# A change to a kernel

A Trainium2 kernel in Tile. Each change is traced through the code before it is run; then its result is given, and at the end why.

## The inputs

From the reference program:

~~~python
D_MODEL = 2048
BATCH = 1
SEQ = 256
DEPTH = 1
DEC_BATCH = 8
DEC_SEQ = 4
PAST_LEN = 2048
PAGE_SIZE = 128
MIX_WIDTH = D_MODEL
GLA_WIDTH = MIX_WIDTH // 2
HGRN_WIDTH = MIX_WIDTH - GLA_WIDTH
GLA_HEADS = 4
GLA_DK = GLA_WIDTH // 2 // GLA_HEADS
GLA_DV = GLA_WIDTH // GLA_HEADS
GLA_RANK = 16
GLA_TAU = 16.0
HGRN_EXPAND = 128
HGRN_HEADS = HGRN_WIDTH // HGRN_EXPAND
HGRN_DI = HGRN_WIDTH // HGRN_HEADS
D_FF = ((8 * D_MODEL // 3 + 255) // 256) * 256
CHUNK = 64
EPS = 1e-6
IN_SIZES = (GLA_HEADS * GLA_DK,
            GLA_HEADS * GLA_DK,
            GLA_WIDTH,
            GLA_RANK,
            GLA_WIDTH,
            HGRN_HEADS * HGRN_EXPAND,
            HGRN_HEADS * HGRN_EXPAND,
            HGRN_WIDTH,
            HGRN_WIDTH)
IN_WIDTH = sum(IN_SIZES)
kernel_name = "hymba_gla_hgrn2_macaron_step"
_drawn_inputs = setup_inputs
def setup_inputs(seed: int = 0) -> dict:
    key = jax.random.key(seed)
    ks = jax.random.split(key, 16)
    f32 = jnp.float32
    def nrm(k, shape, scale):
        return jax.random.normal(k, shape, f32) * scale
    return {
        "x_prompt": nrm(ks[0], (BATCH, SEQ, D_MODEL), 1.0),
        "x_sample": nrm(ks[1], (DEC_BATCH, DEC_SEQ, D_MODEL), 1.0),
        "state_gla": nrm(ks[2], (DEPTH, DEC_BATCH, GLA_HEADS, GLA_DK, GLA_DV), 1.0),
        "state_hgrn": nrm(ks[3], (DEPTH, DEC_BATCH, HGRN_HEADS, HGRN_EXPAND, HGRN_DI), 1.0),
        "norm_gains": 1.0 + nrm(ks[4], (DEPTH, 6, D_MODEL), 0.02),
        "ffn1_w_in": nrm(ks[5], (DEPTH, D_MODEL, 2 * D_FF), D_MODEL ** -0.5),
        "ffn1_w_out": nrm(ks[6], (DEPTH, D_FF, D_MODEL), D_FF ** -0.5),
        "ffn2_w_in": nrm(ks[7], (DEPTH, D_MODEL, 2 * D_FF), D_MODEL ** -0.5),
        "ffn2_w_out": nrm(ks[8], (DEPTH, D_FF, D_MODEL), D_FF ** -0.5),
        "mix_w_in": nrm(ks[9], (DEPTH, D_MODEL, IN_WIDTH), D_MODEL ** -0.5),
        "gla_w_gate_up": nrm(ks[10], (DEPTH, GLA_RANK, GLA_HEADS * GLA_DK), GLA_RANK ** -0.5),
        "gla_b_gate": nrm(ks[11], (DEPTH, GLA_HEADS * GLA_DK), 0.01),
        "gla_norm": 1.0 + nrm(ks[12], (DEPTH, GLA_DV), 0.02),
        "hgrn_gamma": nrm(ks[13], (DEPTH, HGRN_HEADS * HGRN_EXPAND), 0.1),
        "hgrn_norm": 1.0 + nrm(ks[14], (DEPTH, HGRN_DI), 0.02),
        "mix_w_out": nrm(ks[15], (DEPTH, MIX_WIDTH, D_MODEL), MIX_WIDTH ** -0.5),
    }
def setup_inputs(seed=0):
    import zlib
    import numpy as np
    out = dict(_drawn_inputs(seed))
    spreads = {}
    factors = {'gla_b_gate': 8.0, 'gla_norm': 5.893, 'hgrn_norm': 5.808}
    for name, (base, spread) in spreads.items():
        noise = np.random.default_rng([zlib.crc32(name.encode()), seed]).standard_normal(out[name].shape)
        drawn = base * np.exp(spread * noise) if base else spread * noise
        out[name] = __import__('jax').numpy.asarray(drawn.astype(out[name].dtype))
    for name, factor in factors.items():
        out[name] = (out[name] * factor).astype(out[name].dtype)
    return out
~~~

## The kernel

This version passes the check below. Parts that the changes do not touch are left out, as marked.

~~~python
import math
from contextlib import ExitStack
import concourse.bass as bass
import concourse.tile as tile
from concourse import mybir
from concourse.masks import make_identity
from concourse._compat import with_exitstack
F32 = mybir.dt.float32
F32R = mybir.dt.float32r
U8 = mybir.dt.uint8
AF = mybir.ActivationFunctionType
ALU = mybir.AluOpType
PSUM = bass.MemoryType.PSUM
P = 128
TP = 256
TS = 32
T = TP + TS
NB = 8
ST = 4
D = 2048
KT = D // P
DFF = 5632
CH = 512
NCH = DFF // CH
EPS = 1e-6
LEVELS = 8
QSCALE = 128.0 ** -0.5
RAW_BUFS = 3
# ... lines 29 to 34 stand in the diff
        self.srcs, self.raws, self.parts = [], {}, {}
        self.loaded = self.split = self.used = 0
        self.extra, self.extra_units = None, ()
        self.behind = None
    def begin_extra(self, pool, units):
        self.extra, self.extra_units = pool, units
    def add(self, src):
        self.srcs.append(src)
    def load(self):
        i, src = self.loaded, self.srcs[self.loaded]
# ... lines 45 to 53 left out
    def fill(self):
# ... lines 55 to 57 left out
        for _ in self.pieces(1):
# ... lines 59 to 76 left out
    def ahead(self, most=99):
# ... lines 78 to 82 left out
        self.fill()
        while self.split < len(self.srcs) and self.room() and most:
            self.part()
            self.fill()
            most -= 1
    def next(self):
        if self.used >= self.split:
            self.ahead()
# ... lines 91 to 102 stand in the diff
    hlp = ctx.enter_context(tc.tile_pool(name="hlp", bufs=HL_BUFS))
    mmp = ctx.enter_context(tc.tile_pool(name="mmp", bufs=5, space=PSUM))
    aux = ctx.enter_context(tc.tile_pool(name="aux", bufs=3, space=PSUM))
    sqp = ctx.enter_context(tc.tile_pool(name="sqp", bufs=2))
    colp = ctx.enter_context(tc.tile_pool(name="colp", bufs=2))
    tables = {AF.Exp: "natural_log_exp_and_others", AF.Ln: "natural_log_exp_and_others",
# ... lines 109 to 119 left out
    def act(out, in_, func, **kw):
        act_set(func)
        ins = S.activation(out, in_, func, **kw).ins
        order(ins, cur["load"])
        cur["users"].append(ins)
        return ins
    def mmtile(name):
        return mmp.tile([P, 512], F32, name=name, tag="mm")
    def auxtile(name):
        return aux.tile([P, 512], F32, name=name, tag="aux")
    W = Weights(tc, rawp, hlp)
    def block_units(w, col, k0, nk, width=512):
# ... lines 132 to 165 left out
    for col in (2064, 2576, 6160, 6672):
# ... lines 167 to 171 left out
    ident = const.tile([P, P], F32, name="ident")
# ... lines 173 to 175 left out
    epst = const.tile([P, 1], F32, name="epst")
# ... lines 177 to 180 left out
    lb = const.tile([P, 8], F32, name="lb")
    omlb = const.tile([P, 8], F32, name="omlb")
    AHEAD = 4
# ... lines 184 to 190 left out
    rp = xpool.tile([P, T], F32, name="rp")
    acc = xpool.tile([P, T], F32, name="acc")
# ... lines 193 to 219 left out
    tp = auxtile("tp_prm")
# ... lines 221 to 224 left out
        tp = auxtile(f"tp_x{k}")
# ... lines 226 to 245 left out
        tp = auxtile("tp_prm2")
# ... lines 247 to 252 left out
        V.tensor_tensor(lb, gam, gam, op=ALU.max)
        V.tensor_tensor(lb, gam, lb, op=ALU.subtract)
        act(lb, lb, AF.Exp)
        V.reciprocal(omlb, lb)
        V.tensor_tensor(omlb, lb, omlb, op=ALU.mult)
        V.tensor_tensor(lb, omlb, omlb, op=ALU.subtract)
        V.tensor_scalar(omlb, lb, -1.0, 1.0, op0=ALU.mult, op1=ALU.add)
    def sq_add(src, k, pool=0, late=KT, n=KT):
        sq = acc if k == 0 else sqp.tile([P, T], F32, name="sq", tag="sq")
# ... lines 262 to 278 left out
        ps = auxtile(name)
# ... lines 280 to 285 left out
        ms = auxtile(name)
# ... lines 287 to 346 left out
        rc, fill.mean = mean_cols(auxtile(name), parts, 0, 3, True)
# ... lines 348 to 362 left out
        fill.go = go
# ... lines 364 to 367 left out
        ps = [mmtile(f"{name}_{f}") for f in range(nf)]
# ... lines 369 to 402 left out
    def ffn(tag, gcol, gnext, pn, before, fill=None):
        final = gnext is None
        border = []
        with ExitStack() as pools:
# ... lines 407 to 414 left out
                    def run():
                        V.tensor_tensor(g, g, rt, op=ALU.mult)
                        act(g, g, AF.Silu)
# ... lines 418 to 444 left out
            def last_pool():
                zp = pools.enter_context(tc.tile_pool(name="last", bufs=1, side="right", reuse_waits="tile"))
# ... lines 447 to 458 left out
            def do_out(c, n):
# ... lines 460 to 467 left out
                for o in range(4):
                    def ev(f, ps):
# ... lines 470 to 474 left out
                        if end:
                            m = KT - 1 if final else KT - 2
                            sq = sq_add(y[k], k, 0, m - 1, m)
# ... lines 478 to 514 left out
    def finish(last, rest, zt, xt):
        (zT, zS, _), (xT, xS, _) = zt, xt
        ms = auxtile("postf")
        rc, _ = mean_cols(ms, [[sq[:, t * P:(t + 1) * P] for t in range(2)] for sq in (acc, last)], 0, 2, True)
        four = []
        for sq in (acc, last):
# ... lines 521 to 524 left out
        rcs, _ = mean_cols(ms, four, 2, 3, False)
        def add(z, x, t):
            V.scalar_tensor_tensor(z, z, rc[:, t:t + 1] if t < 2 else rcs, x, op0=ALU.mult, op1=ALU.add)
        for s in range(4):
            c = slice(s * 512, (s + 1) * 512)
            rest(s)
            if s == 3:
                add(zS, xS, 2)
                for q in range(4):
                    nc.sync.dma_start(y_sample[:, :, q * 512:(q + 1) * 512].rearrange("b t c -> (b t) c"),
                                      zS[q * TS:(q + 1) * TS, :])
            for t in range(2):
                add(zT[:, t, c], xT[:, t, c], t)
                nc.sync.dma_start(y_prompt[0, t * P:(t + 1) * P, c], zT[:, t, c])
    def mixer(pn, border):
        with ExitStack() as mx:
            gp = mx.enter_context(tc.tile_pool(name="gp", bufs=2))
            cst = mx.enter_context(tc.tile_pool(name="cst", bufs=1))
            tmp = mx.enter_context(tc.tile_pool(name="tmp", bufs=2))
            sp = []
            def scan_pool():
                border.pools.close()
                sp.append(mx.enter_context(tc.tile_pool(name="scan", bufs=2, side="right", reuse_waits="tile")))
# ... lines 548 to 554 stand in the diff
            hgain = cst.tile([P, 3], F32, name="hgain")
            sel = cst.tile([P, TS], F32, name="sel")
# ... lines 557 to 571 stand in the diff
                for t in (*its, *vs32):
                    G.memset(t, 0.0)
                for g in range(2):
                    for i in range(2):
                        G.dma_start(aw[g][16 * i:16 * i + 16, 0:256], gla_up[0][:, 256 * g:256 * g + 256])
                G.memset(ahl[:, 32 * KT:].bitcast(F32), 0.0)
                av = ahl[:, 0:32 * KT].rearrange("p (k c) -> p k c", c=32)
                S.activation(av[:, :, 0:16], araw, AF.Copy)
# ... lines 580 to 589 stand in the diff
                    S.activation(ones[dv], onesD, AF.Copy, scale=float(D // dv))
            pn.late.append(setup)
            def halves(t, h, right):
                v = t[:, :, 0:T if h <= 2 else TP].rearrange("p a (n two k) -> p a n two k", two=2, k=h)
                return v[:, :, :, 1 if right else 0, :]
            def group_tiles(nm):
                return {n: gp.tile([P, 2, T], F32, name=f"{n}_{nm}", tag=n) for n in ("q", "k", "f")}
            def by_token(tp, src, src3):
                for t in range(2):
                    PE.transpose(tp[:, t * P:(t + 1) * P], src[:, t * P:(t + 1) * P], ident)
                PE.transpose(tp[0:96, TP:TP + P], src3, ident)
            def stack(dst, tp, low):
                S.activation(dst, tp[0:96, TP:TP + P], AF.Copy)
                r = slice(low, low + TS)
                V.tensor_tensor(dst[r, :], tp[r, TP:TP + P], dst[r, :].bitcast(F32), op=ALU.subtract)
            def vtiles(nm):
                vs32.append(vs32.pop(0))
                return (gp.tile([P, 2, 512], F32, name=f"V{nm}", tag="V"), vs32[-1],
                        gp.tile([96, 512], F32R, name=f"Vs{nm}", tag="Vs"))
            turns = []
            def ev_v(Vt, V32, Vs, y0=8):
                def ev(f, ps):
                    vt = y[y0 + f]
# ... lines 613 to 616 left out
                    def turn():
                        tp = auxtile("tp_v")
                        by_token(tp, vt, v3.rearrange("p n t -> p (n t)"))
                        c = slice(f * P, (f + 1) * P)
                        S.activation(Vt[:, 0:2, c], tp[:, 0:TP].rearrange("p (t c) -> p t c", c=P), AF.Copy)
                        S.activation(V32[0:TS, c], tp[0:TS, TP:TP + P], AF.Copy)
                        stack(Vs[:, c], tp, TS)
                    turns.append(turn)
                return ev
            def log_sigmoid(out, z):
                e = tmp.tile([P, T], F32, name="ls", tag="ls")
                S.activation(e, z, AF.Abs)
# ... lines 629 to 634 stand in the diff
                nv = dv // P
                nb = 512 // dv
                Q = sp[0].tile([P, 2, T], F32, name="Q", tag="Q", bufs=1)
                fs, c = [d["f"]], 0
                F = sp[0].tile([P, 2, 278], F32, name="F", tag="F", bufs=1)
                for n in (144, 72, 32, 16, 8, 4, 2):
                    fs.append(F[:, :, c:c + n])
                    c += n
                X = rp[:, 0:2 * P].rearrange("p (a c) -> p a c", c=P)
                loads = [(a, b0) for a in range(2) for b0 in range(0, NB, nb)]
                states = {}
                def load_state():
                    if loads:
                        a, b0 = loads.pop(0)
                        t = sp[0].tile([P, nb, dv], F32, name="s0", tag="s0", bufs=5)
                        nc.sync.dma_start(t, s0[b0:b0 + nb, a].rearrange("b p v -> p b v"))
                        states[a, b0] = t
                def own():
                    ps = auxtile("sc_d")
                    for i in range(2):
                        for a in range(2):
                            c = (i * 2 + a) * P
                            PE.matmul(ps[:, c:c + P], k[:, a, i * P:(i + 1) * P], q[:, a, i * P:(i + 1) * P],
                                      start=c == 0, stop=True, skip_group_check=True)
                    return ps
                def own_put(ps):
                    V.copy_predicated(Dflat, mk[:, 448:576].unsqueeze(1).broadcast_to([P, 4, P]),
                                      ps.rearrange("p (a c) -> p a c", c=P))
# ... lines 663 to 749 left out
                def key_t(a):
                    tp = auxtile("tp_k")
                    by_token(tp, k[:, a, :], K3[:, a].rearrange("p n t -> p (n t)"))
                    return tp
                def key_e(a, tp):
                    kd = sp[0].tile([P, 2, P], F32, name="kd", tag="kd")
                    ks = sp[0].tile([96, P], F32R, name="ks", tag="ks")
                    V.tensor_copy(kd, tp[:, 0:TP].rearrange("p (t c) -> p t c", c=P))
                    stack(ks, tp, 2 * TS)
                    kds[a] = kd, ks
                def apart(a, b0):
                    src = kds[a][1] if gla else Vs[:, a * P:(a + 1) * P]
                    bd = sp[0].tile([96, nb, P], F32R, name="bd", tag="bd")
                    V.tensor_tensor(bd, src.bitcast(F32).unsqueeze(1).broadcast_to([96, nb, P]),
                                    bmask[:, b0:b0 + nb].unsqueeze(2).broadcast_to([96, nb, P]), op=ALU.mult)
                    bds[a, b0] = bd
                def out(a):
                    vc = Vt[:, :, a * dv:(a + 1) * dv]
                    po, ss = auxtile("o"), auxtile("os")
                    for j in range(nv):
                        vj = vc[:, :, j * P:(j + 1) * P]
                        c0, c1, c2 = j * TP, j * TP + P, (j + 1) * TP
                        PE.matmul(po[:, c0:c1], vj[:, 0, :], Dg[:, 0, a, :], start=j == 0, stop=True, skip_group_check=True)
                        PE.matmul(po[:, c1:c2], vj[:, 0, :], X[:, a, :], start=False, stop=False, skip_group_check=True)
                        PE.matmul(po[:, c1:c2], vj[:, 1, :], Dg[:, 1, a, :], start=False, stop=True, skip_group_check=True)
                        c0 = TP + j * TS
                        PE.matmul(ss[:, c0:c0 + TS], V32[:, a * dv + j * P:a * dv + (j + 1) * P], Ds[:, a, :],
                                  start=j == 0, stop=False, skip_group_check=True)
                    pos[a] = po, ss
                def final(a):
                    kd, vc = kds[a][0], Vt[:, :, a * dv:(a + 1) * dv]
                    ps = auxtile("st")
                    for t in range(2):
                        PE.matmul(ps[:, 0:dv], kd[:, t, :], vc[:, t, :], start=t == 0, stop=t == 1)
                    st = tmp.tile([P, dv], F32, name="st", tag="st")
                    S.activation(st, ps[:, 0:dv], AF.Copy)
                    G.dma_start(sp_out[a], st)
# ... lines 787 to 796 left out
                def sample(a, b0):
                    s = states.pop((a, b0))
                    ks, bd = kds[a][1], bds.pop((a, b0))
                    ps = auxtile("sn")
# ... lines 801 to 817 left out
                def inter_a(a):
                    ss = pos[a][1]
                    it = its[0]
# ... lines 821 to 823 left out
                def inter_b(a):
                    for j in range(nv):
                        c0 = TP + j * TS
                        PE.matmul(pos[a][1][:, c0:c0 + TS], its[0][:, j * P:(j + 1) * P], sel, start=False, stop=True,
                                  skip_group_check=True)
                def norm_a(a):
                    for j in range(nv):
                        yt = y[ytile0 + a * nv + j]
                        S.activation(yt[:, 0:TP], pos[a][0][:, j * TP:(j + 1) * TP], AF.Copy)
                        S.activation(yt[:, TP:T], pos[a][1][:, TP + j * TS:TP + (j + 1) * TS], AF.Copy)
                        sq = sqp.tile([P, T], F32, name="hsq", tag="sq")
                        S.activation(sq, yt, AF.Square)
                        if j == 1:
                            V.tensor_tensor(sq, sq, sqs[a], op=ALU.add)
                        sqs[a] = sq
                    h = sqp.tile([P, T], F32R, name="nh", tag="pn")
                    l = sqp.tile([P, T], F32R, name="nl", tag="pn")
                    S.activation(h, sqs[a], AF.Copy)
                    V.tensor_tensor(l, sqs[a], h.bitcast(F32), op=ALU.subtract)
                    sqs[a] = h, l
                def norm_b(a):
                    mss[a] = auxtile("hms")
# ... lines 846 to 862 stand in the diff
                out(0)
                key_e(0, tp)
                apart(0, 0)
                yield
                for a in range(2):
                    for b0 in range(0, NB, nb):
                        if b0 + nb < NB:
                            apart(a, b0 + nb)
                            halve(a, b0 + nb)
                        if b0 == 0:
                            final(a)
                        sample(a, b0)
                        if a == 0 and b0 == nb:
                            tp = key_t(1)
                        yield
                        if a == 0 and b0 == nb:
                            key_e(1, tp)
                    if a == 0:
                        apart(1, 0)
                        halve(1, 0)
                    inter_a(a)
                    yield
                    inter_b(a)
                    norm_a(a)
                    later.append([lambda: None, lambda: None, lambda a=a: norm_b(a), lambda a=a: norm_c(a)])
# ... lines 888 to 893 stand in the diff
                due = list(later)
                if turns and k != 0:
                    turns.pop(0)()
                step(k)
                for f in due:
                    f.pop(0)()
                    if not f:
                        later.remove(f)
            def step(k):
                if k is not None and gens and gens[0][2] and k < SCAN_LAG:
# ... lines 904 to 913 left out
            def ev_gla(d, first):
                def ev(f, ps):
                    dst = d["q"][:, f, :] if f < 2 else d["k"][:, f - 2, :]
                    scale = QSCALE if f < 2 else 1.0
# ... lines 918 to 923 left out
            def a_lr():
                ps = mmtile("a_lr")
                for k in range(KT):
                    for i, m in enumerate(xrhs(k)):
                        PE.matmul(ps[:, 0:T], ahl[:, 32 * k:32 * k + P], m, start=k + i == 0, stop=k + i == KT)
                V.tensor_tensor(alr[0:32, :], ps[0:32, 0:T], rt[0:32, :], op=ALU.mult)
            def gla_decay(d, g):
                for f in range(2):
                    a = 2 * g + f
                    zp = auxtile("zp")
# ... lines 934 to 941 stand in the diff
                    ls = tmp.tile([P, T], F32, name="lsg", tag="lsg")
                    V.tensor_tensor(z, ps, rt, op=ALU.mult)
                    log_sigmoid(ls, z)
                    if f >= 2:
                        act(ls, ls, AF.Exp)
                        V.scalar_tensor_tensor(d["q"][:, f - 2, :], z, QSCALE, ls, op0=ALU.mult, op1=ALU.mult)
                        return
                    hd = 2 * g + f
                    V.tensor_tensor(z, ls, z, op=ALU.subtract)
# ... lines 951 to 957 stand in the diff
                block(f"qk{g}", KT, xrhs, ev_gla(d, g == 0), tick=tick if g else pn.tick0, most=99 if g else 1,
                      fill=None if g else border.fill)
                if g == 0:
                    scan_pool()
                vt = vtiles(f"g{g}")
                if g == 0:
                    block("v0", KT, xrhs, ev_v(*vt), tick=pn.tick1)
                    lower_bounds()
                    a_lr()
                    gla_decay(d, g)
# ... lines 968 to 974 stand in the diff
                if kind == "hi":
                    written(g)
                    vts[g] = vtiles(f"h{g}")
                    block(f"hi{g}", KT, xrhs, ev_v(*vts[g], 8 + 4 * g), tick=tick)
                else:
                    written(g)
                    ds[g] = group_tiles(f"h{g}")
                    block(f"hfq{g}", KT, xrhs, ev_hgrn(ds[g], g), tick=tick)
                for j in list(ds):
# ... lines 984 to 990 stand in the diff
                def ev(f, ps):
                    t = 4 * n + f
                    z = tmp.tile([P, T], F32, name="z", tag="z")
                    V.tensor_tensor(z, ps, rt, op=ALU.mult)
                    if n < 2:
                        s = tmp.tile([P, T], F32, name="lsg", tag="lsg")
                        log_sigmoid(s, z)
                        act(s, s, AF.Exp)
                        V.tensor_tensor(y[t], y[t], z, op=ALU.mult)
# ... lines 1000 to 1004 left out
            def split_y(t):
                S.activation(xh[t], y[t], AF.Copy)
                V.tensor_tensor(xl[t], y[t], xh[t].bitcast(F32), op=ALU.subtract)
            def tick_silu(k):
                if k == 13:
                    written(9)
                    act_set(AF.Silu)
                else:
                    tick(k)
# ... lines 1014 to 1023 stand in the diff
        border.fill.old()
        for o in range(4):
            def ev(f, ps):
                k = 4 * o + f
                S.activation(y[k], ps, AF.Copy)
                sq = sq_add(y[k], k, 0, KT - 2, KT - 2)
                border.fill.new(k)
                if k >= KT - 2:
                    lasts.append(sq)
            block(f"mo{o}", KT, xrhs, ev, tail=2 if o == 3 else 1, hold=o == 3)
        return post_norm(lambda k: gain(3, k), 4, lasts, "postm", border.fill), border
    class Border:
        def __init__(self, n, gains, gnext):
            self.pools = ExitStack()
            W.begin_extra(self.pools.enter_context(tc.tile_pool(name=f"hx{gnext}", bufs=2, side="right")), wider(n))
            self.fill = Fill(self.pools.enter_context(tc.tile_pool(name=f"fl{gnext}", bufs=1, side="right")),
                             f"fill{gnext}", gains, gnext)
    pn = PreNorm("pre1", x_tile, AHEAD)
# ... lines 1042 to 1059 left out
def kernel(**inputs):
# ... lines 1061 to 1066 left out
    arrays, args = {}, []
    for name in _INS + ["masks"]:
        a = _masks() if name == "masks" else _np.ascontiguousarray(inputs[name])
        arrays[f"in_{name}_dram"] = a
        args.append(nc.dram_tensor(f"in_{name}_dram", a.shape, _mybir.dt.from_np(a.dtype), kind="ExternalInput").ap())
    for i, shape in enumerate(_OUTS):
        args.append(nc.dram_tensor(f"out_{i}_dram", shape, _mybir.dt.float32, kind="ExternalOutput").ap())
# ... lines 1074 to 1077 left out
~~~

## The check

Each version is built for the chip and then run in the instruction-level simulator with its race detector on. The run must end, and the outputs must be finite and agree with the reference within bounds. A version can fail by a data race, a semaphore race, a deadlock, NaN or inf, wrong values, a read of memory that it has not written, or a refusal by the build. The simulator fills memory that was never written with NaN and refuses most reads of bytes that still belong to an earlier tile. Tile gives a tile its slot at its first write; tiles of one tag take their slots in the order in which the code first writes them, while other ready work may be reordered; a deadlock over slots is found when the kernel is built. The race detector takes semaphore waits and drains, with what follows from them, as order. Queue order serves between TensorE's matmuls and transposes, except in the row-tile case below; on another engine it does not order a compute instruction's write after an earlier compute instruction's read, whatever the distance. It also counts as data races, when nothing orders them, two engines on one PSUM bank and 32-partition quadrant, reads included; two matmuls from different row tiles of one tiling mode into one bank and quadrant; and two Pool instructions in which different Q7 cores both read or both write the same 16 partitions, the cores being counted from each operand's start partition. A wait on an engine's compute instruction covers its earlier compute instructions. Most reads of SBUF or PSUM bytes last written under another tensor's name are refused, padding included.

## Change 1, to the kernel above

~~~diff
--- before.py
+++ after.py
@@ -29,6 +29,7 @@
 HL_BUFS = 4
 SCAN_LAG = 4
 X_EARLY = 12
+SPAN = 60.0
 class Weights:
     def __init__(self, tc, rawp, hlp):
         self.tc, self.nc, self.rawp, self.hlp = tc, tc.nc, rawp, hlp
@@ -91,12 +92,22 @@
         p = self.parts.pop(self.used)
         self.used += 1
         return p
+def trunk_kernel(tc, *args):
+    with tc.tile_pool(name="guard", bufs=1) as pool:
+        span = pool.tile([P, 2, 12], F32, name="span")
+        over = pool.tile([1, 1], mybir.dt.int32, name="over")
+        trunk(tc, *args, (span, over))
+        again = tc.nc.values_load(over[0:1, 0:1], min_val=0, max_val=1)
+        with tc.If(again > 0, preferred_fallthrough_block=False):
+            trunk(tc, *args, None)
 @with_exitstack
-def trunk_kernel(ctx, tc, x_prompt, x_sample, state_gla, state_hgrn, norm_gains, f1_in, f1_out, f2_in, f2_out,
-                 mix_in, gla_up, gla_b, gla_norm, hgrn_gamma, hgrn_norm, mix_out, masks,
-                 y_prompt, y_sample, sgp, shp, sgs, shs):
+def trunk(ctx, tc, x_prompt, x_sample, state_gla, state_hgrn, norm_gains, f1_in, f1_out, f2_in, f2_out,
+          mix_in, gla_up, gla_b, gla_norm, hgrn_gamma, hgrn_norm, mix_out, masks,
+          y_prompt, y_sample, sgp, shp, sgs, shs, guard):
     nc = tc.nc
     V, S, G, PE = nc.vector, nc.scalar, nc.gpsimd, nc.tensor
+    blockwise = guard is not None
+    span, over = guard or (None, None)
     const = ctx.enter_context(tc.tile_pool(name="const", bufs=1))
     xpool = ctx.enter_context(tc.tile_pool(name="xpool", bufs=1))
     rawp = ctx.enter_context(tc.tile_pool(name="rawp", bufs=RAW_BUFS))
@@ -548,7 +559,10 @@
                 its.append(sp[0].tile([P, 256], F32, name="it", bufs=1))
                 for i in range(2):
                     vs32.append(sp[0].tile([P, 512], F32, name=f"vs{i}", bufs=1))
-                    qm.append(sp[0].tile([P, 9 * 64], F32R, name=f"qm{i}", bufs=1))
+                    if not blockwise:
+                        qm.append(sp[0].tile([P, 9 * 64], F32R, name=f"qm{i}", bufs=1))
+                if blockwise:
+                    qm.append(sp[0].tile([P, 2, 9 * TS], F32, name="qm", bufs=1))
             ones = {dv: cst.tile([P, P], F32R, name=f"ones{dv}") for dv in (256, 128)}
             mk = cst.tile([P, 576], U8, name="mk")
             bmask = cst.tile([96, NB], F32, name="bmask")
@@ -557,15 +571,45 @@
             its, vs32, qm = [], [], []
             aw, alr = y[KT - 2:], y[KT - 3]
             ahl = gp.tile([P, 32 * KT + 96], F32R, name="ahl", tag="V")
-            Dg = cst.tile([P, 2, 2, P], F32, name="Dg")
             Ds = cst.tile([P, 2, TS], F32, name="Ds")
-            Dflat = Dg.rearrange("p i a c -> p (i a) c")
+            if blockwise:
+                Dg = cst.tile([P, 2, 3 * P], F32, name="Dg")
+                tri = cst.tile([P, 3 * P], U8, name="tri")
+                tri64 = cst.tile([P, P], U8, name="tri64")
+                tri4 = cst.tile([TS, TS], U8, name="tri4")
+                resets = [cst.tile([P, T], F32, name=f"reset{i}") for i in range(2)]
+            else:
+                Dg = cst.tile([P, 2, 2, P], F32, name="Dg")
+                Dflat = Dg.rearrange("p i a c -> p (i a) c")
+            def block_masks():
+                m = sp[0].tile([P, 3 * P], F32, name="mf", tag="Qv", bufs=1)
+                G.memset(m, 1.0)
+                for c in (0, 2 * P):
+                    G.affine_select(m[:, c:c + P], m[:, c:c + P], pattern=[[1, P]], compare_op=ALU.is_ge, fill=0.0,
+                                    base=0, channel_multiplier=-1)
+                G.tensor_copy(tri, m)
+                G.memset(m[0:64, 64:P], 0.0)
+                G.tensor_copy(tri64, m[:, 0:P])
+                m4 = m[0:TS, P:P + TS].rearrange("p (b t) -> p b t", t=ST)
+                G.affine_select(m4, m4, pattern=[[-ST, NB], [0, ST]], compare_op=ALU.is_ge, fill=0.0, base=0,
+                                channel_multiplier=1)
+                G.affine_select(m4, m4, pattern=[[ST, NB], [1, ST]], compare_op=ALU.is_ge, fill=0.0, base=0,
+                                channel_multiplier=-1)
+                G.tensor_copy(tri4, m[0:TS, P:P + TS])
+                for r, b in zip(resets, (TP, 64)):
+                    G.memset(r, 1.0)
+                    G.memset(r[:, 0:TP:b], 0.0)
+                    G.memset(r[:, TP:T:ST], 0.0)
+                G.memset(span, 0.0)
             def setup():
-                mi32 = sp[0].tile([P, 576], mybir.dt.int32, name="mi32", tag="Q", bufs=1)
+                if blockwise:
+                    block_masks()
+                else:
+                    mi32 = sp[0].tile([P, 576], mybir.dt.int32, name="mi32", tag="Q", bufs=1)
+                    G.dma_start(mi32, masks[:, 0:576])
                 bm32 = tmp.tile([96, NB], mybir.dt.int32, name="bm32", tag="qs")
                 araw = tmp.tile([P, KT, 16], F32, name="araw", tag="ls")
                 S.dma_start(araw, mi[:, 2048:2064].rearrange("(k p) c -> p k c", p=P))
-                G.dma_start(mi32, masks[:, 0:576])
                 G.dma_start(bm32, masks[0:96, 576:584])
                 for t in (*aw, alr):
                     G.memset(t, 0.0)
@@ -580,10 +624,14 @@
                 V.tensor_tensor(av[:, :, 16:32], araw, av[:, :, 0:16].bitcast(F32), op=ALU.subtract)
                 G.memset(Dg, 0.0)
                 G.memset(Ds, 0.0)
-                G.tensor_copy(mk, mi32)
-                for a in range(2):
-                    G.memset(qm[a].bitcast(F32), 0.0)
+                if not blockwise:
+                    G.tensor_copy(mk, mi32)
+                for t in qm:
+                    G.memset(t.bitcast(F32) if t.dtype == F32R else t, 0.0)
                 V.tensor_tensor(sel, ident[:, 0:TS], ident[:, TS:2 * TS], op=ALU.add)
+                if blockwise:
+                    for i in (2, 3):
+                        V.tensor_tensor(sel, sel, ident[:, i * TS:(i + 1) * TS], op=ALU.add)
                 G.tensor_copy(bmask, bm32)
                 V.tensor_scalar(hgain, prm[:, 108:111], -0.5, None, op0=ALU.mult)
                 for dv in (256, 128):
@@ -629,6 +677,17 @@
                 act(e, e, AF.Exp, scale=-1.0)
                 act(e, e, AF.Ln, bias=1.0)
                 V.scalar_tensor_tensor(out, z, 0.0, e, op0=ALU.min, op1=ALU.subtract)
+            def head_norm(ms, yts, gla):
+                r0 = tmp.tile([P, T], F32, name="r0", tag="lsg")
+                r1 = tmp.tile([P, T], F32, name="r1", tag="ls")
+                act(r0, ms[:, 0:T], AF.Ln, bias=epst)
+                act(r0, r0, AF.Exp, scale=-0.5)
+                S.activation(r1, r0, AF.Square)
+                V.scalar_tensor_tensor(r1, ms[:, 0:T], EPS, r1, op0=ALU.add, op1=ALU.mult)
+                V.scalar_tensor_tensor(r1, r1, -3.0, r0, op0=ALU.add, op1=ALU.mult)
+                for j, yt in enumerate(yts):
+                    V.scalar_tensor_tensor(yt, yt, hgain[:, j:j + 1] if gla else hgain[:, 2:3], r1,
+                                           op0=ALU.mult, op1=ALU.mult)
             def scan(d, Vt, V32, Vs, gla, ytile0, s0, sp_out, ss_out):
                 q, k = d["q"], d["k"]
                 dv = 256 if gla else 128
@@ -846,17 +905,7 @@
                     for j in range(2):
                         PE.matmul(mss[a][:, 0:T], ones[dv], sqs[a][j], start=j == 0, stop=j == 1)
                 def norm_c(a):
-                    r0 = tmp.tile([P, T], F32, name="r0", tag="lsg")
-                    r1 = tmp.tile([P, T], F32, name="r1", tag="ls")
-                    act(r0, mss[a][:, 0:T], AF.Ln, bias=epst)
-                    act(r0, r0, AF.Exp, scale=-0.5)
-                    S.activation(r1, r0, AF.Square)
-                    V.scalar_tensor_tensor(r1, mss[a][:, 0:T], EPS, r1, op0=ALU.add, op1=ALU.mult)
-                    V.scalar_tensor_tensor(r1, r1, -3.0, r0, op0=ALU.add, op1=ALU.mult)
-                    for j in range(nv):
-                        yt = y[ytile0 + a * nv + j]
-                        V.scalar_tensor_tensor(yt, yt, hgain[:, j:j + 1] if gla else hgain[:, 2:3], r1,
-                                               op0=ALU.mult, op1=ALU.mult)
+                    head_norm(mss[a], [y[ytile0 + a * nv + j] for j in range(nv)], gla)
                 tp = key_t(0)
                 halve(0, 0)
                 yield
@@ -888,6 +937,257 @@
                     yield
                     if a == 0:
                         out(1)
+                        yield
+            def block_scan(d, Vt, V32, Vs, gla, ytile0, s0, sp_out, ss_out):
+                q, k, f = d["q"], d["k"], d["f"]
+                dv = 256 if gla else 128
+                nv, nb = dv // P, 512 // dv
+                B = TP if gla else 64
+                n = TP // B
+                unit = 1.0 / 16.0 if gla else 1.0
+                nt = NB // nb
+                loads = [(a, b0) for a in range(2) for b0 in range(0, NB, nb)]
+                states = {}
+                def load_state(m=1):
+                    for _ in range(min(m, len(loads))):
+                        a, b0 = loads.pop(0)
+                        t = sp[0].tile([P, nb, dv], F32, name="s0", tag="s0", bufs=8)
+                        nc.sync.dma_start(t, s0[b0:b0 + nb, a].rearrange("b p v -> p b v"))
+                        states[a, b0] = t
+                def blocks(t):
+                    return (t[:, :, 0:TP].rearrange("p a (n b) -> p a n b", b=B),
+                            t[:, :, TP:T].rearrange("p a (n b) -> p a n b", b=ST))
+                def b64(t):
+                    return t.rearrange("p a (n b) -> p a n b", b=64)
+                def col(t, i, m):
+                    return t[:, :, i:i + m].unsqueeze(3)
+                small = sp[0].tile([P, 2, 64], F32, name="small", tag="small")
+                mid, A, D = (small[:, :, 12 * i:12 * i + n + NB] for i in range(3))
+                g6, g7, gk, gs = (small[:, :, c:c + w] for c, w in ((36, 2), (38, 2), (40, 4), (44, 1)))
+                K3 = acc[:, 0:6 * TS].rearrange("p (a n t) -> p a n t", a=2, n=3)
+                Qs = rp[:, 0:2 * TS].rearrange("p (a t) -> p a t", a=2)
+                ep = sp[0].tile([P, 2, T], F32, name="ep", tag="ep", bufs=1)
+                E = blocks(ep)
+                C = [e[:, :, :, e.shape[3] - 1:] for e in E]
+                for a in range(2):
+                    V.tensor_tensor_scan(f[:, a, :], resets[0 if gla else 1], f[:, a, :], 0.0, op0=ALU.mult, op1=ALU.add)
+                load_state()
+                yield
+                for x_, c in zip(blocks(f), (0, n)):
+                    h = x_.shape[3] // 2
+                    V.tensor_copy(col(mid, c, x_.shape[2]), x_[:, :, :, h - 1:h])
+                    V.tensor_tensor(x_, x_, col(mid, c, x_.shape[2]).broadcast_to(x_.shape), op=ALU.subtract)
+                act(ep, f, AF.Exp, scale=unit)
+                act(A, mid, AF.Exp, scale=unit)
+                load_state()
+                yield
+                for x_, c in zip(blocks(f), (0, 4)):
+                    s_ = col(span, c, x_.shape[2])
+                    for i, u in ((0, unit), (x_.shape[3] - 1, -unit)):
+                        V.scalar_tensor_tensor(s_, x_[:, :, :, i:i + 1], u, s_, op0=ALU.mult, op1=ALU.max)
+                act(f, f, AF.Exp, scale=-unit)
+                if gla:
+                    V.tensor_tensor(q, q, ep, op=ALU.mult)
+                    qs = q[:, :, TP:T]
+                else:
+                    Qv = sp[0].tile([P, 2, 2, 192], F32, name="Qv", tag="Qv", bufs=1)
+                    halves_ = lambda t: t[:, :, 0:TP].rearrange("p a (i c) -> p a i c", c=P)
+                    V.tensor_tensor(Qv[:, :, :, 0:P], halves_(q), halves_(ep), op=ALU.mult)
+                    V.tensor_tensor(Qs, q[:, :, TP:T], ep[:, :, TP:T], op=ALU.mult)
+                    qs = Qs
+                if gla:
+                    load_state()
+                yield
+                V.tensor_tensor(k, k, f, op=ALU.mult)
+                V.tensor_tensor(col(D, n, NB), col(A, n, NB), C[1], op=ALU.mult)
+                if not gla:
+                    V.tensor_tensor(col(D, 0, n), col(A, 0, n), C[0], op=ALU.mult)
+                    V.tensor_tensor(g6.unsqueeze(3), col(A, 1, 3)[:, :, 0:3:2], C[0][:, :, 0:4:2], op=ALU.mult)
+                    V.tensor_copy(g7[:, :, 0:1], A[:, :, 2:3])
+                    V.tensor_tensor(g7[:, :, 1:2], A[:, :, 3:4], D[:, :, 2:3], op=ALU.mult)
+                    V.tensor_copy(gk[:, :, 1:4:2].unsqueeze(3), C[0][:, :, 1:4:2])
+                    V.tensor_tensor(gk[:, :, 0:4:2].unsqueeze(3), C[0][:, :, 0:4:2], D[:, :, 1:4:2].unsqueeze(3), op=ALU.mult)
+                    V.tensor_tensor(gs, D[:, :, 2:3], D[:, :, 3:4], op=ALU.mult)
+                    V.tensor_tensor(Qv[:, :, :, P:192], Qv[:, :, :, 64:P], g6.unsqueeze(3).broadcast_to([P, 2, 2, 64]),
+                                    op=ALU.mult)
+                if gla:
+                    load_state()
+                yield
+                if not gla:
+                    Ks0 = sp[0].tile([P, 2, P], F32, name="Ks0", tag="Ks0", bufs=1)
+                    Kd = sp[0].tile([P, 2, TP], F32, name="Kd", tag="Kd", bufs=1)
+                    q7 = sp[0].tile([P, 2, P], F32, name="q7", tag="q7", bufs=1)
+                    V.tensor_tensor(b64(Kd), b64(k[:, :, 0:TP]), gk.unsqueeze(3).broadcast_to([P, 2, 4, 64]),
+                                    op=ALU.mult)
+                    V.tensor_tensor(b64(q7), Qv[:, :, 1, 0:P].rearrange("p a (n b) -> p a n b", b=64),
+                                    g7.unsqueeze(3).broadcast_to([P, 2, 2, 64]), op=ALU.mult)
+                qmv = qm[0].rearrange("p a (b c) -> p a b c", c=36)[:, :, :, 0:ST]
+                V.tensor_tensor(qmv, qs.rearrange("p a (b t) -> p a b t", t=ST), col(A, n, NB).broadcast_to([P, 2, NB, ST]),
+                                op=ALU.mult)
+                for a in range(2):
+                    shape = [P, 3, NB, ST]
+                    V.tensor_tensor(K3[:, a].rearrange("p n (b t) -> p n b t", t=ST),
+                                    blocks(k)[1][:, a].unsqueeze(1).broadcast_to(shape),
+                                    C[1][:, a].unsqueeze(1).broadcast_to(shape), op=ALU.mult)
+                yield
+                def own(ps, a):
+                    PE.matmul(ps[0:TS, 384 + a * TS:384 + (a + 1) * TS], k[:, a, TP:T], qs[:, a], start=False, stop=True,
+                              skip_group_check=True)
+                def own_put(ps, a0, a1):
+                    V.copy_predicated(Ds[0:TS, a0:a1], tri4.unsqueeze(1).broadcast_to([TS, a1 - a0, TS]),
+                                      ps[0:TS, 384 + a0 * TS:384 + a1 * TS].rearrange("p (a c) -> p a c", c=TS))
+                if gla:
+                    for a in range(2):
+                        ps = auxtile("sc")
+                        PE.matmul(ps[:, 0:TP], k[:, a, 0:P], q[:, a, 0:TP], start=True, stop=True, skip_group_check=True)
+                        PE.matmul(ps[:, TP:3 * P], k[:, a, P:TP], q[:, a, P:TP], start=False, stop=True,
+                                  skip_group_check=True)
+                        own(ps, a)
+                        V.copy_predicated(Dg[:, a], tri, ps[:, 0:3 * P])
+                        own_put(ps, a, a + 1)
+                        yield
+                else:
+                    for i in range(2):
+                        ps = auxtile("sc")
+                        for a in range(2):
+                            PE.matmul(ps[:, a * 192:(a + 1) * 192], k[:, a, i * P:(i + 1) * P], Qv[:, a, i, :],
+                                      start=a == 0, stop=True, skip_group_check=True)
+                        pv = ps[:, 0:384].rearrange("p (a c) -> p a c", c=192)
+                        dst = Dg[:, :, 2 * P * i:2 * P * i + P]
+                        if i == 0:
+                            for a in range(2):
+                                own(ps, a)
+                            V.tensor_tensor(Ks0, Kd[:, :, 0:P], gs.broadcast_to([P, 2, P]), op=ALU.mult)
+                        V.copy_predicated(dst, tri64.unsqueeze(1).broadcast_to([P, 2, P]), pv[:, :, 0:P])
+                        S.activation(dst[0:64, :, 64:P], pv[0:64, :, P:192], AF.Copy)
+                        if i == 0:
+                            own_put(ps, 0, 2)
+                        yield
+                    ps = auxtile("sc7")
+                    for a in range(2):
+                        PE.matmul(ps[:, a * P:(a + 1) * P], Kd[:, a, 0:P], q7[:, a, :], start=a == 0, stop=True,
+                                  skip_group_check=True)
+                    S.activation(Dg[:, :, P:TP], ps[:, 0:TP].rearrange("p (a c) -> p a c", c=P), AF.Copy)
+                    yield
+                kds, bds, sqs, pos, its_, mss = {}, {}, {}, {}, {}, {}
+                def key_t(a):
+                    tp = auxtile("tp_k")
+                    for t in range(2):
+                        src = k[:, a, t * P:(t + 1) * P] if gla else Kd[:, a, P:TP] if t else Ks0[:, a]
+                        PE.transpose(tp[:, t * P:(t + 1) * P], src, ident)
+                    PE.transpose(tp[0:96, TP:TP + P], K3[:, a].rearrange("p n t -> p (n t)"), ident)
+                    return tp
+                def key_e(a, tp):
+                    kd = sp[0].tile([P, 2, P], F32, name="kd", tag="kd")
+                    ks = sp[0].tile([96, P], F32R, name="ks", tag="ks")
+                    V.tensor_copy(kd, tp[:, 0:TP].rearrange("p (t c) -> p t c", c=P))
+                    stack(ks, tp, 2 * TS)
+                    kds[a] = kd, ks
+                def apart(a, b0):
+                    src = kds[a][1] if gla else Vs[:, a * P:(a + 1) * P]
+                    bd = sp[0].tile([96, nb, P], F32R, name="bd", tag="bd")
+                    V.tensor_tensor(bd, src.bitcast(F32).unsqueeze(1).broadcast_to([96, nb, P]),
+                                    bmask[:, b0:b0 + nb].unsqueeze(2).broadcast_to([96, nb, P]), op=ALU.mult)
+                    bds[a, b0] = bd
+                def run(a):
+                    ss = auxtile("os")
+                    w = dv // 4
+                    for b in range(NB):
+                        r = slice(b % 4 * TS, (b % 4 + 1) * TS)
+                        PE.matmul(ss[r, 0:dv], qm[0][:, a, b * TS:(b + 1) * TS], states[a, b // nb * nb][:, b % nb, :],
+                                  start=b < 4, stop=False, skip_group_check=True)
+                    for i in range(4):
+                        PE.matmul(ss[i * TS:(i + 1) * TS, i * w:(i + 1) * w], Ds[:, a, :],
+                                  V32[:, a * dv + i * w:a * dv + (i + 1) * w], start=False, stop=True, skip_group_check=True)
+                    it = sp[0].tile([P, dv], F32, name="it", tag="it")
+                    S.activation(it, ss[:, 0:dv], AF.Copy)
+                    its_[a] = it
+                def out(a):
+                    po = auxtile("o")
+                    for j in range(nv):
+                        v = [Vt[:, t, a * dv + j * P:a * dv + (j + 1) * P] for t in range(2)]
+                        PE.matmul(po[:, j * TP:(j + 1) * TP], v[0], Dg[:, a, 0:TP], start=j == 0, stop=False,
+                                  skip_group_check=True)
+                        PE.matmul(po[:, j * TP + P:(j + 1) * TP], v[1], Dg[:, a, TP:3 * P], start=False, stop=True,
+                                  skip_group_check=True)
+                    pz = auxtile("oz")
+                    for j in range(nv):
+                        PE.matmul(pz[:, j * TS:(j + 1) * TS], its_[a][:, j * P:(j + 1) * P], sel, start=j == 0, stop=True,
+                                  skip_group_check=True)
+                    pos[a] = po, pz
+                def final(a):
+                    kd, vc = kds[a][0], Vt[:, :, a * dv:(a + 1) * dv]
+                    ps = auxtile("st")
+                    for t in range(2):
+                        PE.matmul(ps[:, 0:dv], kd[:, t, :], vc[:, t, :], start=t == 0, stop=t == 1)
+                    st = tmp.tile([P, dv], F32, name="st", tag="st")
+                    if gla:
+                        S.activation(st, ps[:, 0:dv], AF.Copy, scale=ep[:, a, TP - 1:TP])
+                    else:
+                        S.activation(st, ps[:, 0:dv], AF.Copy)
+                    G.dma_start(sp_out[a], st)
+                def sample(a, b0):
+                    s = states.pop((a, b0))
+                    ks, bd = kds[a][1], bds.pop((a, b0))
+                    ps = auxtile("sn")
+                    if gla:
+                        for i in range(nb):
+                            PE.matmul(ps[:, i * dv:(i + 1) * dv], bd[:, i, :], Vs[:, a * dv:(a + 1) * dv],
+                                      start=i == 0, stop=True, skip_group_check=True)
+                    else:
+                        PE.matmul(ps, ks, bd.rearrange("p b c -> p (b c)"), start=True, stop=True)
+                    for i in range(nb):
+                        b = b0 + i
+                        V.scalar_tensor_tensor(s[:, i, :], s[:, i, :], D[:, a, n + b:n + b + 1],
+                                               ps[:, i * dv:(i + 1) * dv], op0=ALU.mult, op1=ALU.add)
+                    G.dma_start(ss_out[b0:b0 + nb, a].rearrange("b p v -> p b v"), s)
+                def norm_a(a):
+                    for j in range(nv):
+                        yt = y[ytile0 + a * nv + j]
+                        S.activation(yt[:, 0:TP], pos[a][0][:, j * TP:(j + 1) * TP], AF.Copy)
+                        S.activation(yt[:, TP:T], pos[a][1][:, j * TS:(j + 1) * TS], AF.Copy)
+                        sq = sqp.tile([P, T], F32, name="hsq", tag="sq")
+                        S.activation(sq, yt, AF.Square)
+                        if j == 1:
+                            V.tensor_tensor(sq, sq, sqs[a], op=ALU.add)
+                        sqs[a] = sq
+                    h = sqp.tile([P, T], F32R, name="nh", tag="pn")
+                    l = sqp.tile([P, T], F32R, name="nl", tag="pn")
+                    S.activation(h, sqs[a], AF.Copy)
+                    V.tensor_tensor(l, sqs[a], h.bitcast(F32), op=ALU.subtract)
+                    sqs[a] = h, l
+                def norm_b(a):
+                    mss[a] = auxtile("hms")
+                    for j in range(2):
+                        PE.matmul(mss[a][:, 0:T], ones[dv], sqs[a][j], start=j == 0, stop=j == 1)
+                def norm_c(a):
+                    head_norm(mss[a], [y[ytile0 + a * nv + j] for j in range(nv)], gla)
+                tp = key_t(0)
+                yield
+                key_e(0, tp)
+                apart(0, 0)
+                yield
+                for a in range(2):
+                    run(a)
+                    yield
+                    final(a)
+                    apart(a, nb)
+                    load_state()
+                    yield
+                    out(a)
+                    yield
+                    norm_a(a)
+                    later.append([lambda: None, lambda: None, lambda a=a: norm_b(a), lambda a=a: norm_c(a)])
+                    for b0 in range(0, NB, nb):
+                        sample(a, b0)
+                        load_state()
+                        if b0 + 2 * nb < NB:
+                            apart(a, b0 + 2 * nb)
+                        if a == 0 and b0 == NB - 2 * nb:
+                            tp = key_t(1)
+                        if a == 0 and b0 == NB - nb:
+                            key_e(1, tp)
+                            apart(1, 0)
                         yield
             gens, later = [], []
             def tick(k=None):
@@ -934,8 +1234,9 @@
                     PE.matmul(zp[:, 0:T], aw[g][:, f * P:(f + 1) * P], alr, start=True, stop=True)
                     z = tmp.tile([P, T], F32, name="z", tag="z")
                     V.tensor_scalar(z, zp[:, 0:T], prm[:, 96 + a:97 + a], None, op0=ALU.add)
-                    log_sigmoid(z, z)
-                    act(d["f"][:, f, :], z, AF.Exp, scale=1.0 / 16.0)
+                    log_sigmoid(d["f"][:, f, :] if blockwise else z, z)
+                    if not blockwise:
+                        act(d["f"][:, f, :], z, AF.Exp, scale=1.0 / 16.0)
             def ev_hgrn(d, g):
                 def ev(f, ps):
                     z = tmp.tile([P, T], F32, name="z", tag="z")
@@ -951,7 +1252,11 @@
                     act(z, z, AF.Exp)
                     act(ls, ls, AF.Exp)
                     V.tensor_scalar(d["k"][:, f, :], z, omlb[:, hd:hd + 1], None, op0=ALU.mult)
-                    V.tensor_scalar(d["f"][:, f, :], ls, omlb[:, hd:hd + 1], lb[:, hd:hd + 1], op0=ALU.mult, op1=ALU.add)
+                    if blockwise:
+                        act(d["f"][:, f, :], ls, AF.Ln, scale=omlb[:, hd:hd + 1], bias=lb[:, hd:hd + 1])
+                    else:
+                        V.tensor_scalar(d["f"][:, f, :], ls, omlb[:, hd:hd + 1], lb[:, hd:hd + 1], op0=ALU.mult,
+                                        op1=ALU.add)
                 return ev
             for g in range(2):
                 d = group_tiles(f"g{g}")
@@ -968,7 +1273,7 @@
                 else:
                     gla_decay(d, g)
                     block("v1", KT, xrhs, ev_v(*vt), tick=tick)
-                gens.append((g, scan(d, *vt, True, 4 * g, state_gla[0][:, 2 * g:2 * g + 2],
+                gens.append((g, (block_scan if blockwise else scan)(d, *vt, True, 4 * g, state_gla[0][:, 2 * g:2 * g + 2],
                                      sgp[0, 0, 2 * g:2 * g + 2], sgs[0][:, 2 * g:2 * g + 2]), True))
             ds, vts = {}, {}
             for kind, g in HORDER:
@@ -984,7 +1289,7 @@
                     if j // 2 in vts:
                         c = slice((j % 2) * 256, (j % 2 + 1) * 256)
                         vt, v32, vs = vts[j // 2]
-                        gens.append((2 + j, scan(ds.pop(j), vt[:, :, c], v32[:, c], vs[:, c], False, 8 + 2 * j,
+                        gens.append((2 + j, (block_scan if blockwise else scan)(ds.pop(j), vt[:, :, c], v32[:, c], vs[:, c], False, 8 + 2 * j,
                                                  state_hgrn[0][:, 2 * j:2 * j + 2], shp[0, 0, 2 * j:2 * j + 2],
                                                  shs[0][:, 2 * j:2 * j + 2]), kind == "hfq"))
             def ev_gate(n):
@@ -1014,10 +1319,20 @@
             def tick_last(k):
                 if k < 12:
                     split_y(k)
+            def spans_over():
+                m = tmp.tile([P, 1], F32, name="mspan", tag="mspan")
+                V.tensor_reduce(m, span.rearrange("p a c -> p (a c)"), axis=mybir.AxisListType.X, op=ALU.max)
+                tp = auxtile("tp_span")
+                PE.transpose(tp[0:1, 0:P], m, ident)
+                m1 = tmp.tile([1, 1], F32, name="mspan1", tag="mspan1")
+                V.tensor_reduce(m1, tp[0:1, 0:P], axis=mybir.AxisListType.X, op=ALU.max)
+                V.tensor_scalar(over, m1, SPAN, None, op0=ALU.is_gt)
             for n in range(4):
                 block(f"gate{n}", KT, xrhs, ev_gate(n), tick=(tick, tick, tick_silu, tick_last)[n])
             for t in range(12, KT):
                 split_y(t)
+            if blockwise:
+                spans_over()
             act_set(AF.Sqrt)
         lasts = []
         border = Border(ffn2_start, prm[:, 3 * KT:], 4)
~~~

### Trace

1. Diff in order.
- `SPAN = 60.0` is a new constant.
- `trunk_kernel` becomes a wrapper. It makes the `guard` pool (`span`, `over`), calls `trunk`, loads `over` into a register and calls `trunk` again under `tc.If`.
- `qm` becomes one tile [P,2,288] F32.
- `Dg` becomes [P,2,384]. `tri`, `tri64`, `tri4` and two `resets` are new.
- `block_masks` builds masks on Pool in `mf`, tag "Qv".
- `setup` drops `mi32` in the block form, clears `qm`, and adds two more identity slices to `sel`.
- `head_norm` is moved out of `norm_c`.
- `block_scan` is new: tags small, ep, Qv, Ks0, Kd, q7, it, s0 (8 slots), and aux banks.
- `gla_decay` and `ev_hgrn` now leave logarithms in `f`.
- The generators choose `block_scan`. `spans_over` writes `over`.

2. Masks. `m` is all ones, then columns 0:128 and 256:384 keep c >= p. `tri` is therefore triangle, ones, triangle, which matches scores laid out as key block 0 against 256 queries, then key block 1 against 128. `tri64` clears rows 0:64 of columns 64:128. `m4` sits in columns 128:160, still ones. The first select keeps p >= 4b, the second p <= 4b+t, which is the causal 4-token block. All Pool operands start at partition 0, so each core keeps its own 16 partitions.

3. Scan. `tensor_tensor_scan` computes reset*state + f. `resets[0]` is zero at 0 and at 256, 260, ..., 284. `resets[1]` is zero at 0, 64, 128, 192 and the same sample columns. Each block gets its own running sum. Writing over `f` is elementwise in one pass, at the same address as the read. `mid` is copied before the subtraction. `small` holds mid 0:12, A 12:24, D 24:36, then g6 36:38, g7 38:40, gk 40:44, gs 44:45. No overlap, and only written columns are read: n+NB is 9 for GLA and 12 for HGRN.

4. Do the HGRN factors meet? Query block 1 against key block 0 needs A1*C0, and g6[0] = A[1]*C[0]; g6[1] = A[3]*C[2]. Queries 128:256 against keys 0:128: g7 = A2, then A3*D2; gk = C0*D1, C1, C2*D3, C3. `Ks0` multiplies the first two key blocks by D2*D3, giving decay to token 255. The second half already has it. GLA's final state scales by `ep[:, a, 255]`, the missing C, per key partition. The algebra closes.

5. Does `Dg` keep stale values between heads? GLA fills rows below 64 at columns 64:128. HGRN rewrites exactly those with `dst[0:64, :, 64:P]`, rewrites 128:256 whole, and writes the 64-triangles under the mask. The lower part stays at the memset zero. `Ds` rows 32:128 stay zero also.

6. `qm`. A view with pitch 36 puts block b at 36b. The slice b*32 sees it at column 4b: 0 for b=0, 16 for b=4 (144-128), 28 for b=7 (252-224). Row 4b+t of the output is right and other columns are the memset zero.

7. `run` in PSUM. b=0..3 start in quadrants 0..3 and each clears only its own. b=4..7 add there. The trn2 rule, one bit per quadrant and column with clearing by quadrant as the Trainium skill's PSUM page states it, makes this sound. The `Ds` products add columns i*w in quadrant i. All contractions span 128 rows, so no two row tiles meet. `it` reads [128, dv], all written. `sel` has a one at p%32 after the four identity additions, so `pz` sums the four quadrants once.

8. `own` with `start=False` at columns 384:448. The first matmul of the bank starts over all quadrants, so the bits are clear and it overwrites. HGRN's second `ps` (i=1) does not use them. `sc7` and `oz` start on their first matmul. The `o` bank starts once at j=0; column P:TP gets v[0] then v[1], as intended.

9. States. GLA: loads at four yields give (0,0),(0,2),(0,4),(0,6) before `run(0)`. One plus up to four more bring all eight before `run(1)`. HGRN: two loads before `run(0)`, then the third and fourth. No missing key. At most eight live against `bufs=8`.

10. Slots. `bd` has two: apart(0,0), apart(0,nb), and each later one follows a `sample` that pops. HGRN: at b0=0 `key_t(1)`, at b0=4 `key_e(1)` and apart(1,0). Aux has three banks. Worst case: HGRN `norm_a(0)` at tick t, `norm_b` at t+3 holds `hms`, `out(1)` at t+4 takes `po` and `pz`, and `norm_c` comes after in that tick. Three held, none further wanted before `norm_c`. At t+5 a turn may take one beside po, pz: three again. With `tp_k` held over a yield there is at most one turn and one `sn`. No cycle found.

11. Tag "it". `its[0]` is named "it" with `bufs=1`, and `block_scan` uses tag "it" with no count. If they share the tag, `its[0]` is touched only by the setup memset, and `its_[0]` is last read in `out(0)` before `run(1)` writes. One slot suffices. Whether the builder objects to unequal counts is not shown.

12. Magnitudes. GLA sums 256 log sigmoids over 16, roughly -13 for the block. HGRN's 64 give about -50, split at the middle to about 25 each way. With DEPTH 1, lb is 0 and omlb 1, so `Ln` receives sigmoids, not zero. Even masked scores near e^50 remain finite in fp32, and predication discards them. Spans stay under 60, so `over` is 0.

13. The guard. `span` is cleared in `setup` before any scan and keeps the max of u*x at both block ends. `spans_over` reduces, transposes [P,1] to [1,P], reduces again and writes int32 `over`. The `guard` pool outlives the first `trunk`. The skipped second pass uses `scan`, whose tiles are all still made when `guard` is None. `mk` in the block form is never read.

14. Space. Constants grow by about 3.9 KB. In the scan pool Qv, ep, Kd, Ks0, q7 and small come in, `s0` goes from five slots to eight and "it" gets a second tile, while Q, F, half of `qm` and tiles in the omitted lines go. The total cannot be formed. Operand rules: `Copy` with a pointer scale is a ScalarE operand form; `copy_predicated` takes one PSUM input and a U8 mask, legal.

15. Weighing. No fault follows from the printed lines. The riskiest new access is the four-quadrant accumulation in `run`, closed by `start=b < 4` with `r = slice(b % 4 * TS, ...)`. What remains is a build refusal over space, the shared "it" tag or the conditional second pass. The forecast is a pass.

Verdict before the run: it passes the check (chance of passing: 77 in 100).

### Result

The version was refused by the build.

~~~text
AssertionError: In a pool, same tags must have the same bufs, align_bytes and offset, but bufs 2 != 1 or align_bytes 32 != 32 or offset None != None for it
  line 1197, in tick: step(k)
  line 1207, in step: next(gens[0][1])
  line 1171, in block_scan: run(a)
  line 1102, in run: it = sp[0].tile([P, dv], F32, name="it", tag="it")
~~~

## Trying a fix

Step 11 of the trace named this fault. In the message, 2 is the `scan` pool's default for `it` in `run`; 1 comes from `its.append(... name="it", bufs=1)`, whose default tag is also "it". Counts must agree; one slot suffices.

~~~diff
--- before.py
+++ after.py
@@ -1100,5 +1100,5 @@
                         PE.matmul(ss[i * TS:(i + 1) * TS, i * w:(i + 1) * w], Ds[:, a, :],
                                   V32[:, a * dv + i * w:a * dv + (i + 1) * w], start=False, stop=True, skip_group_check=True)
-                    it = sp[0].tile([P, dv], F32, name="it", tag="it")
+                    it = sp[0].tile([P, dv], F32, name="it", tag="it", bufs=1)
                     S.activation(it, ss[:, 0:dv], AF.Copy)
                     its_[a] = it
~~~

Both requests for "it" now name one slot. The block form only clears `its[0]`, and `out(a)` reads each `it` before the next `run` writes, so no cycle over the slot follows; its columns are fully written. The other printed tags of this pool agree in their counts. The remaining risks were hidden by the early refusal: the SBUF total with eight `s0` slots, and the second pass under `tc.If`. Chance of passing: 72 in 100.

The patched version was refused by the build.

~~~text
ValueError: Not enough space for pool "scan" with 40.5 kb per partition, max_allocated=0 in MemoryType.SB. There was 38.375 kb per partition left
  Pool allocated at kernel.py:558
  line 1390, in kernel: trunk_kernel(tc, *args)
  line 96, in trunk_kernel: with tc.tile_pool(name="guard", bufs=1) as pool:
~~~

### A second try, on top of the first

The "it" refusal is gone; it hid a space fault, since the build stopped while still tracing. Change 1's `scan` pool, in bytes per partition: `s0` 8 x 2048 = 16384, `vs0` and `vs1` 4096, `bd` 4096, "Qv" 3072, `qm` 2304, `ep` 2304, `kd` 2048, `Kd` 2048, and 1024 each for `it`, `small`, `ks`, `Ks0`, `q7`. That is 41472, the message's 40.5 kb; 38.375 kb was left, so 2176 bytes must go. Change 1 set off the overrun with `bufs=8`. Seven slots save only 2048; six save 4096. GLA holds four states before `run(0)`, then a fifth; the sixth load comes after `sample(0, 0)`, and later loads each follow another `sample`. HGRN loads four in all. Other tiles keep needed data, so `s0` is the place.

~~~diff
--- before.py
+++ after.py
@@ -952,5 +952,5 @@
                     for _ in range(min(m, len(loads))):
                         a, b0 = loads.pop(0)
-                        t = sp[0].tile([P, nb, dv], F32, name="s0", tag="s0", bufs=8)
+                        t = sp[0].tile([P, nb, dv], F32, name="s0", tag="s0", bufs=6)
                         nc.sync.dma_start(t, s0[b0:b0 + nb, a].rearrange("b p v -> p b v"))
                         states[a, b0] = t
~~~

The pool falls to 37376 bytes, 36.5 kb against 38.375 kb left. The seventh load waits for the store of the first state, which depends only on work issued before that load, so no slot cycle follows. What could still show is a fault behind the space check: the second pass's own pools beside `guard`, the conditional, or a race in the simulator. These weigh less than the counted total. Chance of passing: 72 in 100.

The patched version passed the check.

The run confirms that the pool builds with equal "it" counts and six `s0` slots and passes the check; it was not run on a chip. The patch cures both faults for the check. It gives up two of eight `s0` slots, hence some loading ahead, and one of two "it" slots. "So `s0` is the place" is too narrow: seven slots plus dropping `mk`, 576 bytes unread in the block form, would also fit by count, untested.

## Why change 1 failed

Two rules decide the case. The first comes from the first message: tiles that share a tag in one pool share one slot count, and likewise one `align_bytes` and one `offset`. In this kernel a tile without a tag is filed under its name, and a tile without a count takes the pool's. Before the change the printed code declared a single tile under that tag, so nothing could clash.

The second rule showed once the first was met: a pool takes, for each tag, its slot count times its largest tile, and the sum must fit in what the other live pools leave. Before the change `s0` had five slots and the block form's own tiles did not exist. `bufs=8` is not the only part of the change behind the overrun: by count the change also makes the tiles of `cst` 3872 bytes larger, which is more than the 2176 bytes that were missing.

On a chip. The build refuses this version, so no program exists and nothing reaches a chip.

The trace in hindsight. Step 11 found the very pair and left it: "Whether the builder objects to unequal counts is not shown." It asked whether one slot would do at run time, although the second tile gets two from the pool default. The printed code hinted at the answer: in the block form, every other repeated tag printed for the scan pool keeps one count, such as "Qv" with `bufs=1` at both `mf` and `Qv`. The notion of one tag sharing one set of `bufs` slots leaves no meaning for two counts.

Step 14 gave up on space with "The total cannot be formed." The space that was left could not be read from the printed lines, but the scan pool's own size could: the sum over its tags in the block form gives exactly the size that the second refusal reports. Step 15 listed both the tag and the space among the remaining build risks, yet forecast a pass.

Step 12 is also loose. About -50 per 64 tokens is a typical sum, not a bound, so "Spans stay under 60" was not shown. In the patched version `act(f, f, AF.Exp, scale=-unit)` still has no clamp before it. It passed, but the result does not show whether a span exceeded 60, since the second pass under `tc.If` exists for that case.

To carry over. When a change adds a tile to an existing pool or gives one another count, list every tile that falls under its tag, untagged ones by their default name included, and compare the effective `bufs`, with the pool's default filled in where none is given, as well as `align_bytes` and `offset`. Then sum slots times largest tile over all the pool's tags, and count what the change adds to the other live pools, since a build that stops early has not yet judged the space.
